# A change to a kernel

A Trainium2 kernel in Tile. Each change is traced through the code before it is run; then its result is given, and at the end why.

## The inputs

From the reference program:

~~~python
D_MODEL = 1024
BATCH = 1
SEQ = 1024
DEPTH = 1
GRID_W = 64
CTX_LEN = 256
N_MIXERS = 2
M_HEADS = 4
M_DV = D_MODEL // M_HEADS
M_DK = M_DV // 2
M_CHUNK = 128
M_PROJ = 2 * M_HEADS * M_DK + 2 * M_HEADS * M_DV + 4 * M_HEADS
F_GROUPS = 8
F_GROUP_DIM = D_MODEL // F_GROUPS
FFN_DIM = 2816
CONV_W = 3
EPS = 1e-6
kernel_name = "hybrid_mlstm_fourier_dit_block"
_drawn_inputs = setup_inputs
def setup_inputs(seed: int = 0) -> dict:
    key = jax.random.key(seed)
    ks = jax.random.split(key, 24)
    D, F = D_MODEL, FFN_DIM
    NA = (DEPTH + N_MIXERS - 1) // N_MIXERS
    NB = DEPTH // N_MIXERS
    nrm = jax.random.normal
    x = nrm(ks[0], (BATCH, SEQ, D), jnp.float32)
    c = nrm(ks[1], (BATCH, D), jnp.float32)
    ctx = nrm(ks[2], (BATCH, CTX_LEN, D), jnp.float32)
    c_ctx = nrm(ks[3], (D,), jnp.float32)
    ada_w = nrm(ks[4], (DEPTH, D, 6 * D), jnp.float32) * D ** -0.5
    ada_b = 0.02 * nrm(ks[5], (DEPTH, 6 * D), jnp.float32)
    pre_mix_g = 1.0 + 0.05 * nrm(ks[6], (DEPTH, D), jnp.float32)
    post_mix_g = 1.0 + 0.05 * nrm(ks[7], (DEPTH, D), jnp.float32)
    pre_ffn_g = 1.0 + 0.05 * nrm(ks[8], (DEPTH, D), jnp.float32)
    post_ffn_g = 1.0 + 0.05 * nrm(ks[9], (DEPTH, D), jnp.float32)
    ffn_up_w = nrm(ks[10], (DEPTH, D, 2 * F), jnp.float32) * D ** -0.5
    ffn_conv_w = nrm(ks[11], (DEPTH, CONV_W, F), jnp.float32) * CONV_W ** -0.5
    ffn_conv_b = 0.02 * nrm(ks[12], (DEPTH, F), jnp.float32)
    ffn_down_w = nrm(ks[13], (DEPTH, F, D), jnp.float32) * F ** -0.5
    m_in_w = nrm(ks[14], (NA, D, M_PROJ), jnp.float32) * D ** -0.5
    lin_b = 0.02 * nrm(ks[15], (NA, M_PROJ - 4 * M_HEADS), jnp.float32)
    f_base = jnp.linspace(3.0, 6.0, M_HEADS, dtype=jnp.float32)
    gn = 0.1 * nrm(ks[16], (NA, 4, M_HEADS), jnp.float32)
    gate_b = gn + jnp.stack([jnp.zeros_like(f_base), f_base, jnp.zeros_like(f_base), f_base])[None]
    m_in_b = jnp.concatenate([lin_b, gate_b.reshape(NA, 4 * M_HEADS)], axis=-1)
    m_norm_g = 1.0 + 0.05 * nrm(ks[17], (NA, M_HEADS * M_DV), jnp.float32)
    m_out_w = nrm(ks[18], (NA, M_HEADS * M_DV, D), jnp.float32) * (M_HEADS * M_DV) ** -0.5
    f_out_w = nrm(ks[19], (NB, D, D), jnp.float32) * D ** -0.5
    f_out_b = 0.02 * nrm(ks[20], (NB, D), jnp.float32)
    return {"x": x, "c": c, "ctx": ctx, "c_ctx": c_ctx,
            "ada_w": ada_w, "ada_b": ada_b,
            "pre_mix_g": pre_mix_g, "post_mix_g": post_mix_g,
            "pre_ffn_g": pre_ffn_g, "post_ffn_g": post_ffn_g,
            "ffn_up_w": ffn_up_w, "ffn_conv_w": ffn_conv_w, "ffn_conv_b": ffn_conv_b,
            "ffn_down_w": ffn_down_w,
            "m_in_w": m_in_w, "m_in_b": m_in_b, "m_norm_g": m_norm_g, "m_out_w": m_out_w,
            "f_out_w": f_out_w, "f_out_b": f_out_b}
def setup_inputs(seed=0):
    import zlib
    import numpy as np
    out = dict(_drawn_inputs(seed))
    spreads = {}
    factors = {'ffn_conv_b': 7.751}
    for name, (base, spread) in spreads.items():
        noise = np.random.default_rng([zlib.crc32(name.encode()), seed]).standard_normal(out[name].shape)
        drawn = base * np.exp(spread * noise) if base else spread * noise
        out[name] = __import__('jax').numpy.asarray(drawn.astype(out[name].dtype))
    for name, factor in factors.items():
        out[name] = (out[name] * factor).astype(out[name].dtype)
    return out
~~~

## The kernel

This version passes the check below. Parts that the changes do not touch are left out, as marked.

~~~python
from contextlib import ExitStack
import concourse.bass as bass
import concourse.tile as tile
from concourse import bass_utils, mybir
from concourse.masks import make_identity
from concourse._compat import with_exitstack
F32 = mybir.dt.float32
F32R = mybir.dt.float32r
AF = mybir.ActivationFunctionType
ALU = mybir.AluOpType
AX = mybir.AxisListType
P = 128
D = 1024
T = 1024
TC = 256
H = 4
DK = 128
DV = 256
VA = DV + 2
F = 2816
KT = D // P
NF = F // P
NCH = T // P
NJ = NCH + 2
GW = 64
EPS = 1e-6
NEG = -1.0e30
U_Q, U_K, U_O = 0, 4, 8
U_V = 16
U_OUT = U_V + 6
U_UP = U_OUT + 8
U_DN = U_UP + 2 * NF
N_UNITS = U_DN + NF
C_ADAB = 0
C_QB, C_KB, C_OB = 48, 52, 56
C_NG = 64
C_PREMIX, C_POSTMIX, C_PREFFN, C_POSTFFN = 72, 80, 88, 96
C_CW = 104
C_CB = C_CW + 3 * NF
N_COLS = C_CB + NF
@with_exitstack
def kernel_body(
# ... lines 43 to 53 stand in the diff
):
# ... lines 55 to 61 stand in the diff
    PS = psum.tile([P, 8, 512], F32, name="PS")
    O_QKV = (0, 4884)
    O_CB = O_QKV[1] + 4884
# ... lines 65 to 77 stand in the diff
    make_identity(nc, ident)
    ones = const.tile([P, 1], F32, name="ones")
    dve.memset(ones, 1.0)
    mhalf = const.tile([P, 4], F32, name="mhalf")
    dve.memset(mhalf, -0.5)
    cols = const.tile([P, N_COLS], F32, name="cols")
    nc.sync.dma_start(cols, cols_in)
    mask = const.tile([P, 2, P], F32, name="mask")
    dve.memset(mask, 0.0)
    pool.affine_select(mask[:, 0], mask[:, 0], pattern=[[1, P]], compare_op=ALU.is_ge,
                       fill=NEG, base=0, channel_multiplier=-1)
    pool.affine_select(mask[:, 1], mask[:, 1], pattern=[[-1, P]], compare_op=ALU.is_ge,
                       fill=NEG, base=0, channel_multiplier=1)
    qkb = const.tile([P, 4], F32, name="qkb")
    KS = DK ** -0.5
    dve.tensor_scalar(qkb, cols[:, C_KB:C_KB + 4], KS, None, op0=ALU.mult)
    A1 = const.tile([P, 2, KT], F32, name="A1")
    B1 = const.tile([P, 2, KT], F32, name="B1")
    A2 = const.tile([P, KT], F32, name="A2")
    B2 = const.tile([P, KT], F32, name="B2")
# ... lines 98 to 124 stand in the diff
        pe.matmul(o, lh, rl, start=False, stop=False)
        pe.matmul(o, ll, rh, start=False, stop=last)
    def mtile_k(bank, un, kt, t0, n, first, last):
        hi, lo = un
        mm3(PS[:, bank, :n],
            (hi[:, kt * P:(kt + 1) * P], lo[:, kt * P:(kt + 1) * P]),
            (xT(kt, 0, t0, n), xT(kt, 1, t0, n)), first, last)
    def q_ap(h, t0, n):
        o = O_QKV[h % 2]
        return a(o + t0, n)
    def k_ap(h, t0, n):
        o = O_QKV[h % 2] + 1024
        return a(o + t0, n)
    def v_ap(h):
        o = O_QKV[h % 2] + 2304
        return a(o, NJ * VA).rearrange("p (c v) -> p c v", v=VA)
    def evac_q(h, bank, t0, n):
# ... lines 142 to 169 stand in the diff
        s = accs[:, 0:1] if which == 0 else accs[:, 2:3]
        t = accs[:, 1:2] if which == 0 else accs[:, 3:4]
        ada_unit(2 * kt, which, s)
        ada_unit(2 * kt + 1, which, t)
        dve.scalar_tensor_tensor(s, s, cols[:, C_ADAB + 2 * kt:C_ADAB + 2 * kt + 1], ones,
# ... lines 175 to 206 stand in the diff
        return acc_i[0]
    B_TR, B_S, B_NUM, B_DC = 3, 4, 5, 7
    GT = const.tile([P, NJ, 16], F32, name="GT")
# ... lines 210 to 216 stand in the diff
    def v_chunk(h, vu, n, c):
        bank = acc_bank()
        for kt in range(KT):
            (hi, lo), o = vu[kt]
            mm3(PS[:, bank, :n],
                (xT(kt, 0, c * P, P), xT(kt, 1, c * P, P)),
                (hi[:, o:o + n], lo[:, o:o + n]), kt == 0, kt == KT - 1)
        dve.tensor_tensor(v_ap(h)[:, c, 0:DV], PS[:, bank, :DV], vb[:, :DV], op=ALU.add)
        if h == 0:
            j = c - 8 if c >= 8 else c + 2
            dve.tensor_tensor(GT[:, j], PS[:, bank, DV:272], vb[:, DV:272], op=ALU.add)
    def load_vb(h):
        nc.sync.dma_start(vb[:, :DV], vbias_in[:, h * DV:(h + 1) * DV].broadcast_to([P, DV]))
# ... lines 230 to 248 stand in the diff
            if not rest:
                return
            u = rest.pop(0)
            i = u - 16
            ada_unit(u, 0, accs[:, 4 + i:5 + i])
            if not rest:
                b = cols[:, C_ADAB + 16:C_ADAB + 48]
                r = accs[:, 4:36]
                dve.tensor_tensor(r, r, b, op=ALU.add)
                dve.tensor_copy(B2, accs[:, 4:12])
                dve.scalar_tensor_tensor(A2, accs[:, 12:20], 1.0, cols[:, C_PREFFN:C_PREFFN + KT],
# ... lines 260 to 275 stand in the diff
    a_t = const.tile([P, P], F32, name="a_t")
    def g4(t):
        return t.rearrange("p (d r) -> p d r", d=2)[:, :, :40].rearrange("p d (h j) -> p d h j", h=4)
    gtmp = [O_BC + i * P for i in range(14)]
    cum = a(gtmp[0], 2 * P).rearrange("p (d t) -> p d t", d=2)
    dve.tensor_scalar(cum, mask, 1.0, None, op0=ALU.add)
    dve.tensor_scalar(cum, cum, 0.0, None, op0=ALU.max)
    LI, FF, E1, LF, BB, ML, MM, CMR, CMT, Z1, Z2 = [a(o, P) for o in gtmp[2:13]]
    for t in (LI, FF, u_t):
        dve.memset(t, 0.0)
    for t, o in ((LI, 0), (FF, 4)):
        g = g4(t)
        dve.tensor_copy(g[:, 0], GT[:, :, o:o + 4].rearrange("p j h -> p h j"))
        dve.tensor_copy(g[:, 1, :, 0:2], GT[:, 1::-1, 8 + o:12 + o].rearrange("p j h -> p h j"))
        dve.tensor_copy(g[:, 1, :, 2:], GT[:, 9:1:-1, 8 + o:12 + o].rearrange("p j h -> p h j"))
    dve.scalar_tensor_tensor(E1, FF, -1.0, FF, op0=ALU.mult, op1=ALU.min)
    act.activation(E1, E1, AF.Exp)
    act.activation(E1, E1, AF.Ln, bias=1.0)
    dve.scalar_tensor_tensor(LF, FF, 0.0, E1, op0=ALU.min, op1=ALU.subtract)
    gb = PS[:, B_TR]
    for d in range(2):
        pe.matmul(gb[:, d * 64:(d + 1) * 64], cum[:, d], LF[:, d * 64:(d + 1) * 64], start=True, stop=True)
    pe.matmul(gb[:, 128:256], ones.broadcast_to([P, P]), LF, start=True, stop=True)
    dve.tensor_copy(BB, gb[:, 0:128])
    dve.tensor_copy(Z1, gb[:, 128:256])
    dve.tensor_tensor(u_t, LI, BB, op=ALU.subtract)
    pe.transpose(gb[:, 0:128], u_t, ident)
# ... lines 303 to 309 left out
    pe.transpose(gb[:, 0:128], CMR, ident)
    pe.matmul(gb[:, 128:256], cml.broadcast_to([P, P]), ident, start=True, stop=True)
    dve.tensor_copy(CMT, gb[:, 0:128])
    dve.tensor_copy(E1, gb[:, 128:256])
    dve.tensor_scalar(g4(E1)[:, :, :, 0], g4(E1)[:, :, :, 0], 0.0, None, op0=ALU.max)
    dve.memset(LF, 0.0)
    dve.memset(g4(LF)[:, :, :, 0], NEG)
    dve.tensor_copy(g4(LF)[:, 0, :, 1:], g4(Z1)[:, 0, :, :9])
    dve.tensor_copy(g4(LF)[:, 1, :, 1:], g4(Z1)[:, 1, :, :9])
    dve.tensor_tensor_scan(ML, LF, E1, 0.0, op0=ALU.add, op1=ALU.max)
    dve.memset(MM, 0.0)
    for d in range(2):
        dve.tensor_tensor(g4(MM)[:, d, :, 1:], g4(ML)[:, d, :, :9], g4(Z1)[:, d, :, :9], op=ALU.add)
    dve.tensor_tensor(a_t, MM, ML, op=ALU.subtract)
    dve.tensor_tensor(ws_t, u_t, ML, op=ALU.subtract)
    dve.tensor_tensor(CMT, CMT, MM, op=ALU.max)
    dve.tensor_tensor(Z1, MM, CMT, op=ALU.subtract)
    dve.scalar_tensor_tensor(fl_t, BB, -1.0, CMT, op0=ALU.mult, op1=ALU.subtract)
    act.activation(a_t, a_t, AF.Exp)
    act.activation(ws_t, ws_t, AF.Exp)
    act.activation(fl_t, fl_t, AF.Exp)
    act.activation(Z1, Z1, AF.Exp)
    pe.transpose(gb[:, 0:128], CMT, ident)
    pe.transpose(gb[:, 128:256], Z1, ident)
    mw = a(O_BC + 2048, 2 * P)
# ... lines 335 to 343 stand in the diff
            c = j + 8 if j < 2 else j - 2
        else:
            c = 9 - j
        ctr[0] += 1
        kp = wk(1024 + (ctr[0] % 3) * P, P)
        col = 64 * d + 10 * h + j
        pe.transpose(PS[:, B_TR, :P], k_ap(h, c * P, P), ident)
        act.activation(kp, PS[:, B_TR, :P], AF.Copy, scale=ws_t[:, col:col + 1])
        pe.matmul(PS[:, B_DC, :257], kp, v_ap(h)[:, c, :257], start=True, stop=True)
        if src is None:
            dve.tensor_copy(dst, PS[:, B_DC, :257])
        else:
            dve.scalar_tensor_tensor(dst, src, a_t[:, col:col + 1], PS[:, B_DC, :257],
                                     op0=ALU.mult, op1=ALU.add)
    def cb(i):
        return a(O_CB + i * VA, 257)
    def cf(i):
        return a(O_CF + (i % 2) * VA, 257)
    bci = [0]
    def mlstm(h):
        bc = []
        for half in range(2):
            o = O_BC + (bci[0] % 2) * 2048
            bci[0] += 1
            t = a(o, 2048).rearrange("p (d j m t) -> p d j m t", d=2, j=4, m=2)
            bc.append(t)
        def load_bc(half):
            t = bc[half]
            for d in range(2):
                j0 = (2 + 4 * half) if d == 0 else (6 - 4 * half)
                r0 = 64 * d + 10 * h + j0
# ... lines 375 to 386 stand in the diff
        for j in range(2, 9):
            i = 9 - j
            state_step(h, 1, j, cb(i), cb(i - 1))
        state_step(h, 0, 0, None, cf(0))
        state_step(h, 0, 1, cf(0), cf(1))
        load_bc(1)
        for i in range(NCH):
            half, sl = i // 4, i % 4
            t = bc[half]
            slots = (sl, 3 - sl)
            cst = (cf(i + 1), cb(i))
            E = wk((i % 2) * 512, 256).rearrange("p (d t) -> p d t", d=2)
            sT = wk((i % 2) * 512 + 256, 256).rearrange("p (d t) -> p d t", d=2)
            colj = (10 * h + 2 + i, 64 + 10 * h + 9 - i)
            pe.matmul(PS[:, B_S, :P], k_ap(h, i * P, P), q_ap(h, i * P, P), start=True, stop=True)
            for d in range(2):
                act.activation(E[:, d], t[:, d, slots[d], 0], AF.Exp, bias=u_t[:, colj[d]:colj[d] + 1])
            dve.tensor_tensor(sT, E, PS[:, B_S:B_S + 1, :P].broadcast_to([P, 2, P]), op=ALU.mult)
            for d in range(2):
                pe.matmul(PS[:, B_NUM + d, :257], t[:, d, slots[d], 1], cst[d], start=True, stop=False)
            for d in range(2):
                pe.matmul(PS[:, B_NUM + d, :257], sT[:, d], v_ap(h)[:, i, :257], start=False, stop=True)
            if i < NCH - 1:
                state_step(h, 0, 2 + i, cf(i + 1), cf(i))
            den = PS[:, B_NUM:B_NUM + 2, 256]
            r = st[:, 32 + 4 * (i % 2):34 + 4 * (i % 2)]
            step = colj[1] - colj[0]
# ... lines 414 to 463 stand in the diff
        for c in range(2):
            for j in range(4):
                ct = 4 * c + j
# ... lines 467 to 569 stand in the diff
        return aTs[f][:, lo]
    pair = [0]
    def ffn_up(f):
        bg = (pair[0] % 4) * 2
        pair[0] += 1
        for s, b in ((0, bg), (1, bg + 1)):
            hi, lo = unit(w[U_UP + 2 * f + s])
            for kt in range(KT):
                mm3(PS[:, b], (hi[:, kt * P:(kt + 1) * P], lo[:, kt * P:(kt + 1) * P]),
                    (x2(kt, 0), x2(kt, 1)), kt == 0, kt == KT - 1)
        gc = FB[:, f % 2]
        cw = [cols[:, C_CW + t * NF + f:C_CW + t * NF + f + 1] for t in range(3)]
        act.activation(gc, PS[:, bg], AF.Identity, scale=cw[1], bias=cols[:, C_CB + f:C_CB + f + 1])
        g3 = PS[:, bg].rearrange("p (r t) -> p r t", t=GW)
        c3 = gc.rearrange("p (r t) -> p r t", t=GW)
        dve.scalar_tensor_tensor(c3[:, :, 1:], g3[:, :, :GW - 1], cw[0], c3[:, :, 1:], op0=ALU.mult, op1=ALU.add)
        dve.scalar_tensor_tensor(c3[:, :, :GW - 1], g3[:, :, 1:], cw[2], c3[:, :, :GW - 1], op0=ALU.mult, op1=ALU.add)
        act.activation(gc, gc, AF.Silu)
        af = FB[:, 2 + f % 2]
        dve.tensor_tensor(af, gc, PS[:, bg + 1], op=ALU.mult)
        split(aT(f, 0), aT(f, 1), af)
    for half in range(2):
# ... lines 592 to 608 stand in the diff
    wi = g["m_in_w"][0]
    bi = g["m_in_b"][0]
    def col(v):
        return v.reshape(-1, P).T
    def mt(m):
        return m.reshape(KT, P, P).transpose(1, 0, 2).reshape(P, KT * P)
    units = []
    for base, n in ((0, 4), (512, 4), (2048, 8)):
        for i in range(n):
            units.append(mt(wi[:, base + i * P:base + (i + 1) * P]))
    for h in range(1, H):
        for hf in range(2):
            m = wi[hf * 512:(hf + 1) * 512, 1024 + h * DV:1024 + (h + 1) * DV]
            units.append(m.reshape(4, P, DV).transpose(1, 0, 2).reshape(P, 1024))
    def ku(m):
        return m.reshape(2, P, 512).transpose(1, 0, 2).reshape(P, 1024)
    wo = g["m_out_w"][0]
    for ch in range(2):
        for k in range(4):
            units.append(ku(wo[k * 256:(k + 1) * 256, ch * 512:(ch + 1) * 512]))
    up = g["ffn_up_w"][0]
    for f in range(NF):
        units.append(mt(up[:, F + f * P:F + (f + 1) * P]))
        units.append(mt(up[:, f * P:(f + 1) * P]))
    dn = g["ffn_down_w"][0]
    for ch in range(2):
# ... lines 635 to 640 stand in the diff
    for i, (k0, k1) in enumerate(((0, 3), (3, 6), (6, 8))):
        wv0[i, :, :(k1 - k0) * 272] = wv[k0:k1].transpose(1, 0, 2).reshape(P, -1)
    aw = g["ada_w"][0].T.reshape(6, KT, P, D)
    ab = g["ada_b"][0].reshape(6, KT, P)
    order = []
    for kt in range(KT):
        order += [(1, kt), (0, kt)]
    for part in (3, 4, 2, 5):
        order += [(part, kt) for kt in range(KT)]
    ada = np.stack([aw[p_, k] for p_, k in order])
    adab = np.stack([ab[p_, k] for p_, k in order], axis=1)
    cw = g["ffn_conv_w"][0]
    cols = np.concatenate(
        [adab, col(bi[0:512]), col(bi[512:1024]), col(bi[2048:3072]), col(g["m_norm_g"][0]),
         col(g["pre_mix_g"][0]), col(g["post_mix_g"][0]), col(g["pre_ffn_g"][0]), col(g["post_ffn_g"][0]),
# ... lines 656 to 666 stand in the diff
    import concourse.tile as _tile
    from concourse import mybir as _mybir
    from concourse.bass_utils import run_bass_kernel_spmd as _run
    packed = _pack(inputs)
    nc = _bacc.Bacc("TRN2", target_bir_lowering=False, num_devices=1)
    arrays, args = {}, []
    for name in _ARGS:
        v = _np.ascontiguousarray(packed[name])
        arrays[f"in_{name}_dram"] = v
        args.append(nc.dram_tensor(f"in_{name}_dram", v.shape, _mybir.dt.from_np(v.dtype), kind="ExternalInput").ap())
    args.append(nc.dram_tensor("out_0_dram", (T, D), F32, kind="ExternalOutput").ap())
    with _tile.TileContext(nc) as tc:
        kernel_body(tc, *args)
    r = _run(nc, [arrays], core_ids=[0])
    got = r.results[0]["out_0_dram"]
    return got.reshape(1, T, D)
~~~

## The check

Each version is built for the chip and then run in the instruction-level simulator with its race detector on. The run must end, and the outputs must be finite and agree with the reference within bounds. A version can fail by a data race, a semaphore race, a deadlock, NaN or inf, wrong values, a read of memory that it has not written, or a refusal by the build. The simulator fills memory that was never written with NaN and refuses most reads of bytes that still belong to an earlier tile. Tile gives a tile its slot at its first write; tiles of one tag take their slots in the order in which the code first writes them, while other ready work may be reordered; a deadlock over slots is found when the kernel is built.

## Change 1, to the kernel above

~~~diff
--- before.py
+++ after.py
@@ -43,11 +43,15 @@
     ctx: ExitStack,
     tc: tile.TileContext,
     x: bass.AP,
+    x_perm: bass.AP,
+    xT_in: bass.AP,
     ctx_in: bass.AP,
+    ctxT_in: bass.AP,
     crow: bass.AP,
     ada: bass.AP,
     cols_in: bass.AP,
     vbias_in: bass.AP,
+    wp0: bass.AP,
     wv0: bass.AP,
     w: bass.AP,
     out: bass.AP,
@@ -55,7 +59,7 @@
     nc = tc.nc
     pe, act, dve, pool = nc.tensor, nc.scalar, nc.vector, nc.gpsimd
     const = ctx.enter_context(tc.tile_pool(name="const", bufs=1))
-    wraw = ctx.enter_context(tc.tile_pool(name="wraw", bufs=4))
+    wraw = ctx.enter_context(tc.tile_pool(name="wraw", bufs=3))
     whl = ctx.enter_context(tc.tile_pool(name="whl", bufs=3))
     psum = ctx.enter_context(tc.tile_pool(name="psum", bufs=1, space=bass.MemoryType.PSUM))
     dram = ctx.enter_context(tc.tile_pool(name="dram", bufs=1, space=bass.MemoryType.DRAM))
@@ -65,13 +69,14 @@
     O_CF = O_CB + NCH * VA
     O_BC = O_CF + 2 * VA
     O_WK = O_BC + 2 * 2048
-    N_MIX = O_WK + 3328
+    N_MIX = O_WK + 4736
     mixer = ExitStack()
-    xpool = ExitStack()
+    left = ExitStack()
     MIX = mixer.enter_context(
         tc.tile_pool(name="mix", bufs=1, side="right", reuse_waits="tile")).tile([P, N_MIX], F32, name="MIX")
-    XT = xpool.enter_context(
-        tc.tile_pool(name="xt", bufs=1, side="left", reuse_waits="tile")).tile([P, KT * 2560], F32R, name="XT")
+    lpool = left.enter_context(tc.tile_pool(name="lpool", bufs=1, side="left", reuse_waits="tile"))
+    XT = [lpool.tile([P, KT, 2, 512], F32R, name=f"XT{i}", tag=f"half{i}") for i in range(2)]
+    XTC = lpool.tile([P, KT, 2, 256], F32R, name="XTC", tag="ctx")
     def a(off, n):
         return MIX[:, off:off + n]
     ident = const.tile([P, P], F32, name="ident")
@@ -98,27 +103,29 @@
     G12 = const.tile([P, 2, KT], F32, name="G12")
     accs = const.tile([P, 64], F32, name="accs")
     st = const.tile([P, 64], F32, name="st")
-    hsp = dram.tile([T, D], F32, name="hsp")
+    hsp = dram.tile([2, D, 512], F32, name="hsp")
     osp = dram.tile([KT, 2, P, 512], F32, name="osp")
-    x1sp = dram.tile([T, D], F32, name="x1sp")
+    x1sp = dram.tile([2, 4, P, D], F32, name="x1sp")
+    x2sp = dram.tile([2, D, 512], F32, name="x2sp")
     mwsp = dram.tile([P, 2 * P], F32, name="mwsp")
     def load_raw(src, n=1024):
         raw = wraw.tile([P, 1024], F32, name="raw")
         nc.sync.dma_start(raw[:, :n], src)
         return raw
-    def unit(src, n=1024):
+    def unit(src, n=1024, eng=dve):
         raw = load_raw(src, n)
         hi = whl.tile([P, 1024], F32R, name="whi")
         lo = whl.tile([P, 1024], F32R, name="wlo")
         act.copy(hi[:, :n], raw[:, :n])
-        dve.tensor_tensor(lo[:, :n], raw[:, :n], hi.bitcast(F32)[:, :n], op=ALU.subtract)
+        eng.tensor_tensor(lo[:, :n], raw[:, :n], hi.bitcast(F32)[:, :n], op=ALU.subtract)
         return hi, lo
     def xT(kt, lo, t0, n):
-        o = kt * 2560 + lo * 1280 + t0
-        return XT[:, o:o + n]
-    def split(dst_hi, dst_lo, src):
+        if t0 >= T:
+            return XTC[:, kt, lo, t0 - T:t0 - T + n]
+        return XT[t0 // 512][:, kt, lo, t0 % 512:t0 % 512 + n]
+    def split(dst_hi, dst_lo, src, eng=dve):
         act.copy(dst_hi, src)
-        dve.tensor_tensor(dst_lo, src, dst_hi.bitcast(F32), op=ALU.subtract)
+        eng.tensor_tensor(dst_lo, src, dst_hi.bitcast(F32), op=ALU.subtract)
     def mm3(o, lhs, rhs, first, last):
         (lh, ll), (rh, rl) = lhs, rhs
         pe.matmul(o, lh, rh, start=first, stop=False)
@@ -142,28 +149,45 @@
         act.activation(q_ap(h, t0, n), PS[:, bank, :n], AF.Identity, bias=cols[:, C_QB + h:C_QB + h + 1])
     def evac_k(h, bank, t0, n):
         act.activation(k_ap(h, t0, n), PS[:, bank, :n], AF.Identity, bias=qkb[:, h:h + 1], scale=KS)
-    O_SILX = O_WK + 2304
+    O_V0 = O_QKV[0] + 2304
     O_V1 = O_QKV[1] + 2304
-    O_SILC = O_V1 + 1024
-    O_XN = O_CB
-    sil = [a(O_SILX, 1024), a(O_SILC, 1024)]
+    sil = [a(O_WK + 3712, 1024), a(O_V1, 1024)]
+    RS = a(O_WK, T + TC)
+    crow_sb = [a(O_QKV[0] + i * 1024, 1024)[0:1] for i in range(2)]
+    onesrow = const.tile([1, P], F32, name="onesrow")
+    dve.memset(onesrow, 1.0)
     for i in range(2):
-        nc.sync.dma_start(sil[i], crow[i:i + 1].broadcast_to([P, 1024]))
-    for i in range(2):
-        act.activation(sil[i], sil[i], AF.Silu)
-    def xn(i):
-        return a(O_XN + i * 1024, 1024)
+        nc.sync.dma_start(crow_sb[i], crow[i:i + 1])
+        act.activation(crow_sb[i], crow_sb[i], AF.Silu)
+    def bcast_sil(i, bank):
+        for c in range(2):
+            sl = slice(c * 512, (c + 1) * 512)
+            pe.matmul(PS[:, bank + c], onesrow, crow_sb[i][:, sl], start=True, stop=True)
+            act.copy(sil[i][:, sl], PS[:, bank + c])
+    bcast_sil(0, 4)
+    bcast_sil(1, 4)
     def rstd_of(dst, ssum, n, width=1):
         dve.tensor_scalar(dst, ssum, 1.0 / n, EPS, op0=ALU.mult, op1=ALU.add)
         pool.tensor_tensor(dst, dst, mhalf[:, :width], op=ALU.pow)
-    junk_p = O_V1
-    def norm_tile(slot, src, s):
-        nc.sync.dma_start(xn(slot), src)
-        act.activation(a(junk_p, 1024), xn(slot), AF.Square, accum_out=st[:, s:s + 1])
-        rstd_of(st[:, s:s + 1], st[:, s:s + 1], D)
-        dve.tensor_scalar(xn(slot), xn(slot), st[:, s:s + 1], None, op0=ALU.mult)
+    def stat(i, src):
+        xs = a(x_slots[i], 1024)
+        nc.sync.dma_start(xs, src)
+        act.activation(xs, xs, AF.Square, accum_out=st[:, i:i + 1])
+        rstd_of(st[:, i:i + 1], st[:, i:i + 1], D)
+    def stat_rows(s0, n, bank):
+        for i in range(n):
+            pe.matmul(PS[:, bank, i * P:(i + 1) * P], st[:, s0 + i:s0 + i + 1].broadcast_to([P, P]), ident,
+                      start=True, stop=True)
+        act.copy(RS[:, s0 * P:(s0 + n) * P], PS[:, bank, :n * P])
+    ada_i = [0]
+    ada_slots = []
     def ada_unit(u, which, dst):
-        raw = load_raw(ada[u])
+        if ada_slots:
+            ada_i[0] += 1
+            raw = a(ada_slots[ada_i[0] % len(ada_slots)], 1024)
+            nc.sync.dma_start(raw, ada[u])
+        else:
+            raw = load_raw(ada[u])
         dve.scalar_tensor_tensor(raw, raw, 1.0, sil[which], op0=ALU.mult, op1=ALU.mult,
                                  accum_out=dst)
     def ada_mix(kt, which):
@@ -175,32 +199,46 @@
                                  op0=ALU.add, op1=ALU.add)
         dve.tensor_tensor(A1[:, which, kt:kt + 1], s, cols[:, C_PREMIX + kt:C_PREMIX + kt + 1], op=ALU.mult)
         dve.tensor_tensor(B1[:, which, kt:kt + 1], t, cols[:, C_ADAB + 2 * kt + 1:C_ADAB + 2 * kt + 2], op=ALU.add)
-    for i in range(NCH):
-        norm_tile(i, x[i * P:(i + 1) * P, :], i)
-    def make_xT(kt, which, half, bank, tmp):
-        n, t0, base = (512, half * 512, half * 4) if which == 0 else (256, 1024, 0)
-        for j in range(n // P):
-            pe.transpose(PS[:, bank, j * P:(j + 1) * P], xn(base + j)[:, kt * P:(kt + 1) * P], ident)
-        tm = a(tmp, n)
-        act.activation(tm, PS[:, bank, :n], AF.Identity, scale=A1[:, which, kt:kt + 1], bias=B1[:, which, kt:kt + 1])
-        split(xT(kt, 0, t0, n), xT(kt, 1, t0, n), tm)
-    first_units = []
+    xs_i = [0]
+    def make_xT(kt, which, t0, n, src, slots):
+        xs_i[0] += 1
+        xt = a(slots[xs_i[0] % len(slots)], n)
+        nc.sync.dma_start(xt, src)
+        dve.scalar_tensor_tensor(xt, xt, A1[:, which, kt:kt + 1], RS[:, t0:t0 + n], op0=ALU.mult, op1=ALU.mult)
+        tm = a(O_WK + T + TC + (xs_i[0] % 2) * 512, n)
+        act.activation(tm, xt, AF.Identity, bias=B1[:, which, kt:kt + 1])
+        split(xT(kt, 0, t0, n), xT(kt, 1, t0, n), tm, pool)
+    oi = [0]
+    def evac_o(ft, off=3712):
+        def f(bank, t0, n):
+            oi[0] += 1
+            ob = a(O_WK + off + (oi[0] % 2) * 512, 512)
+            act.activation(ob.rearrange("p (q c r) -> p c q r", q=4, c=4),
+                           PS[:, bank].rearrange("p (c q r) -> p c q r", c=4, q=4),
+                           AF.Identity, bias=cols[:, C_OB + ft:C_OB + ft + 1])
+            act.dma_start(osp[ft, t0 // 512], ob)
+        return f
+    x_slots = [O_CB, O_CB + 1024, O_WK + 2688, O_WK + 1408,
+               O_CB, O_CB + 1024, O_BC, O_BC + 1024, O_BC + 2048, O_BC + 3072]
+    ada_slots[:] = [O_BC, O_BC + 1024, O_BC + 2048, O_BC + 3072]
+    ada_mix(0, 0)
+    for i in range(4):
+        stat(i, x[i * P:(i + 1) * P, :])
+    stat_rows(0, 4, 7)
     for kt in range(KT):
-        ada_mix(kt, 0)
-        if kt < 3:
-            first_units.append(unit(w[(U_Q, U_K, U_Q + 1)[kt]]))
-        for half in range(2):
-            make_xT(kt, 0, half, 6 + half, O_V1 + half * 512)
-        if kt < 2:
-            continue
-        for kk in ([0, 1, 2] if kt == 2 else [kt]):
-            for ui in range(3):
-                for half in range(2):
-                    mtile_k(2 * ui + half, first_units[ui], kk, half * 512, 512, kk == 0, kk == KT - 1)
-    for half in range(2):
-        evac_q(0, half, half * 512, 512)
-        evac_k(0, 2 + half, half * 512, 512)
-        evac_q(1, 4 + half, half * 512, 512)
+        if kt:
+            ada_mix(kt, 0)
+        make_xT(kt, 0, 0, 512, xT_in[kt, :, 0:512], [O_V0 + i * 512 for i in range(3)])
+        hi, lo = unit(wp0[kt])
+        for m in range(8):
+            mm3(PS[:, m], (hi[:, m * P:(m + 1) * P], lo[:, m * P:(m + 1) * P]),
+                (xT(kt, 0, 0, 512), xT(kt, 1, 0, 512)), kt == 0, kt == KT - 1)
+    evac_q(0, 0, 0, 512)
+    evac_k(0, 1, 0, 512)
+    evac_q(1, 2, 0, 512)
+    evac_k(1, 3, 0, 512)
+    for m in range(4):
+        evac_o(m, 2688)(4 + m, 0, 512)
     acc_i = [0]
     def acc_bank():
         acc_i[0] = (acc_i[0] + 1) % 3
@@ -210,7 +248,7 @@
     vb = const.tile([P, 272], F32, name="vb")
     def v_units(h):
         if h == 0:
-            us = [unit(wv0[0][:, :816], 816), unit(wv0[1][:, :816], 816), unit(wv0[2][:, :544], 544)]
+            us = [unit(wv0[0][:, :816], 816), unit(wv0[1][:, :816], 816, pool), unit(wv0[2][:, :544], 544, pool)]
             return [(us[kt // 3], (kt % 3) * 272) for kt in range(KT)], 272
         us = [unit(w[U_V + 2 * (h - 1)]), unit(w[U_V + 2 * (h - 1) + 1])]
         return [(us[kt // 4], (kt % 4) * 256) for kt in range(KT)], 256
@@ -230,19 +268,6 @@
         if h == 0:
             nc.sync.dma_start(vb[:, DV:272], vbias_in[:, D:D + 16].broadcast_to([P, 16]))
         dve.memset(v_ap(h)[:, :, DV:VA], 1.0)
-    load_vb(0)
-    vu0, nv0 = v_units(0)
-    for c in range(4):
-        v_chunk(0, vu0, nv0, c)
-    for i in range(2):
-        norm_tile(i, ctx_in[i * P:(i + 1) * P, :], 8 + i)
-    for c in range(4, NCH):
-        v_chunk(0, vu0, nv0, c)
-    for kt in range(KT):
-        ada_mix(kt, 1)
-        make_xT(kt, 1, 0, 6 + kt % 2, O_V1 + (kt % 2) * 512)
-    for c in (8, 9):
-        v_chunk(0, vu0, nv0, c)
     rest = list(range(16, 48))
     def ada_rest(n):
         for _ in range(n):
@@ -260,16 +285,47 @@
                                          op0=ALU.add, op1=ALU.mult)
                 dve.tensor_tensor(G12[:, 0], accs[:, 20:28], cols[:, C_POSTMIX:C_POSTMIX + KT], op=ALU.mult)
                 dve.tensor_tensor(G12[:, 1], accs[:, 28:36], cols[:, C_POSTFFN:C_POSTFFN + KT], op=ALU.mult)
-    def mtile(idx, evac, blocks):
-        un = unit(w[idx])
+    def mtile(idx, evac, blocks, eng=dve):
+        un = unit(w[idx], 1024, eng)
         for t0, n in blocks:
             bank = acc_bank()
             for kt in range(KT):
                 mtile_k(bank, un, kt, t0, n, kt == 0, kt == KT - 1)
             evac(bank, t0, n)
     LAT = [(0, 512), (512, 512)]
+    LAT0 = [(0, 512)]
+    LAT1 = [(512, 512)]
+    YT, HS = [], []
     CTX = [(1024, 256)]
-    mtile(U_K, lambda b, t0, n: evac_k(0, b, t0, n), CTX)
+    load_vb(0)
+    vu0, nv0 = v_units(0)
+    for i in range(4, 8):
+        stat(i, x[i * P:(i + 1) * P, :])
+    for c in range(4):
+        v_chunk(0, vu0, nv0, c)
+    stat_rows(4, 4, B_TR)
+    v1_slots = [O_V1 + 1024 + i * 512 for i in range(3)]
+    for kt in range(KT):
+        make_xT(kt, 0, 512, 512, xT_in[kt, :, 512:1024], v1_slots)
+    pass
+    for i in range(2):
+        stat(8 + i, ctx_in[i * P:(i + 1) * P, :])
+    for c in range(4, NCH):
+        v_chunk(0, vu0, nv0, c)
+    stat_rows(8, 2, B_TR)
+    mtile(U_Q, lambda b, t0, n: evac_q(0, b, t0, n), LAT1, pool)
+    pass
+    for kt in range(KT):
+        if kt in (2, 4, 6, 7) and [4, 5, 6, 7]:
+            f = [4, 5, 6, 7][{2: 0, 4: 1, 6: 2, 7: 3}[kt]] if {2: 0, 4: 1, 6: 2, 7: 3}[kt] < 4 else None
+            if f is not None:
+                mtile(U_O + f, evac_o(f, 2688), LAT0, pool)
+        ada_mix(kt, 1)
+        make_xT(kt, 1, 1024, 256, ctxT_in[kt], v1_slots)
+    for c in (8, 9):
+        v_chunk(0, vu0, nv0, c)
+    mtile(U_K, lambda b, t0, n: evac_k(0, b, t0, n), LAT1 + CTX, pool)
+    ada_slots.clear()
     u_t = const.tile([P, P], F32, name="u_t")
     ws_t = const.tile([P, P], F32, name="ws_t")
     fl_t = const.tile([P, P], F32, name="fl_t")
@@ -335,9 +391,12 @@
     dve.tensor_scalar(mw[:, 0:128], gb[:, 0:128], -1.0, None, op0=ALU.mult)
     dve.tensor_copy(mw[:, 128:256], gb[:, 128:256])
     pool.dma_start(mwsp, mw)
-    hss = const.tile([P, NCH, H], F32, name="hss")
+    hss = const.tile([P, H, NCH], F32, name="hss")
     def wk(o, n):
         return a(O_WK + o, n)
+    def hbuf(g):
+        return wk(1408 + (g % 5) * 256, 256)
+    HT = wk(2688, 1024).rearrange("p (b c r) -> p b c r", b=8, c=4)
     ctr = [0]
     def state_step(h, d, j, src, dst):
         if d == 0:
@@ -375,12 +434,12 @@
                 src = mwsp[r0:r0 + 4].rearrange("(o r) m -> o (r m)", o=1).broadcast_to([P, 1024])
                 nc.sync.dma_start(t[:, d].rearrange("p j m t -> p (j m t)"), src)
             for d in range(2):
-                pool.tensor_tensor(t[:, d, :, 0], t[:, d, :, 0],
+                dve.tensor_tensor(t[:, d, :, 0], t[:, d, :, 0],
                                    mask[:, d:d + 1].broadcast_to([P, 4, P]), op=ALU.add)
                 qv = q_ap(h, half * 512, 512).rearrange("p (c t) -> p c t", c=4)
                 if d == 1:
                     qv = qv[:, ::-1]
-                pool.tensor_tensor(t[:, d, :, 1], t[:, d, :, 1], qv, op=ALU.mult)
+                dve.tensor_tensor(t[:, d, :, 1], t[:, d, :, 1], qv, op=ALU.mult)
         load_bc(0)
         state_step(h, 1, 0, None, cf(0))
         state_step(h, 1, 1, cf(0), cb(7))
@@ -414,50 +473,65 @@
             dve.tensor_tensor(r, den, fl_t[:, colj[0]:colj[1] + 1:step], op=ALU.max)
             dve.scalar_tensor_tensor(r, den, -1.0, r, op0=ALU.mult, op1=ALU.max)
             dve.reciprocal(r, r)
-            hb = wk(1408 + (i % 3) * 256, 256)
+            hb = hbuf(h * NCH + i)
             act.activation(hb, PS[:, B_NUM, :256], AF.Copy, scale=r[:, 0:1])
             dve.scalar_tensor_tensor(hb, PS[:, B_NUM + 1, :256], r[:, 1:2], hb, op0=ALU.mult, op1=ALU.add)
-            act.activation(E.rearrange("p d t -> p (d t)"), hb, AF.Square, accum_out=hss[:, i, h:h + 1])
-            pool.dma_start(hsp[i * P:(i + 1) * P, h * DV:(h + 1) * DV], hb)
-    oi = [0]
-    def evac_o(ft):
-        def f(bank, t0, n):
-            oi[0] += 1
-            ob = wk(2304 + (oi[0] % 2) * 512, 512)
-            act.activation(ob, PS[:, bank], AF.Identity, bias=cols[:, C_OB + ft:C_OB + ft + 1])
-            pool.dma_start(osp[ft, t0 // 512], ob)
-        return f
+            act.activation(E.rearrange("p d t -> p (d t)"), hb, AF.Square, accum_out=hss[:, h, i:i + 1])
+            if sl == 3:
+                s = hss[:, h, i - 3:i + 1]
+                rstd_of(s, s, DV, 4)
+                for c in range(4):
+                    hb = hbuf(h * NCH + i - 3 + c)
+                    dve.tensor_scalar(hb, hb, s[:, c:c + 1], None, op0=ALU.mult)
+                    dve.transpose(HT[:, :, c], hb)
+            if sl == 3:
+                for q in range(4):
+                    dst = hsp[half, h * DV:(h + 1) * DV, q * P:(q + 1) * P]
+                    act.dma_start(dst.rearrange("(b f) t -> f b t", f=32),
+                                   HT[q * 32:(q + 1) * 32].rearrange("p b c r -> p b (c r)"))
     def proj(h):
         if h > 1:
             mtile(U_Q + h, lambda b, t0, n: evac_q(h, b, t0, n), LAT)
-            ada_rest(2)
-        mtile(U_K + h, lambda b, t0, n: evac_k(h, b, t0, n), LAT + CTX)
-        ada_rest(8)
+        else:
+            mtile(U_Q + h, lambda b, t0, n: evac_q(h, b, t0, n), LAT1)
+        ada_rest(2 if h > 1 else 0)
+        mtile(U_K + h, lambda b, t0, n: evac_k(h, b, t0, n), (LAT if h > 1 else LAT1) + CTX)
+        ada_rest(2)
         load_vb(h)
         vu, nv = v_units(h)
         for c in range(10):
             v_chunk(h, vu, nv, c)
-            ada_rest(3)
+            ada_rest(1)
     for h in range(H):
         mlstm(h)
         if h < H - 1:
             proj(h + 1)
         else:
+            YT.append(lpool.tile([P, KT, 2, 512], F32R, name="YT0", tag="half0"))
+            HS.append(lpool.tile([P, 2, 2, 2, 512], F32, name="HS", tag="ctx"))
             for ft in range(KT):
-                mtile(U_O + ft, evac_o(ft), LAT)
+                mtile(U_O + ft, evac_o(ft), LAT1)
+    def yT(half, ft, lo):
+        return YT[half][:, ft, lo]
+    def make_yT(half):
+        for f2 in range(KT // 2):
+            hn, sg = HS[0][:, f2 % 2, 0], HS[0][:, f2 % 2, 1]
+            nc.sync.dma_start(hn, hsp[half, f2 * 256:(f2 + 1) * 256].rearrange("(e p) t -> p e t", p=P))
+            nc.sync.dma_start(sg, osp[2 * f2:2 * f2 + 2, half].rearrange("e p t -> p e t"))
+            act.activation(sg, sg, AF.Sigmoid)
+            for e in range(2):
+                ft = 2 * f2 + e
+                dve.scalar_tensor_tensor(hn[:, e], hn[:, e], cols[:, C_NG + ft:C_NG + ft + 1], sg[:, e],
+                                         op0=ALU.mult, op1=ALU.mult)
+                split(yT(half, ft, 0), yT(half, ft, 1), hn[:, e])
+    make_yT(0)
+    YT.append(lpool.tile([P, KT, 2, 512], F32R, name="YT1", tag="half1"))
     mixer.close()
-    xpool.close()
-    mout = ExitStack()
-    ypool = mout.enter_context(tc.tile_pool(name="ypool", bufs=1, side="left", reuse_waits="tile"))
-    YT = ypool.tile([P, 2 * KT * 1024], F32R, name="YT")
-    HN = ypool.tile([P, 4, 512], F32, name="HN")
-    SG = ypool.tile([P, 2, 512], F32, name="SG")
-    YF = ypool.tile([P, 2, 512], F32, name="YF")
-    G1 = ypool.tile([P, D], F32, name="G1")
     fpool = ctx.enter_context(tc.tile_pool(name="fpool", bufs=1, side="right", reuse_waits="tile"))
     YB = fpool.tile([P, 4, D], F32, name="YB")
     XL = fpool.tile([P, 2, D], F32, name="XL")
     FB = fpool.tile([P, 4, 512], F32, name="FB")
+    G1 = fpool.tile([P, D], F32, name="G1")
     G2 = fpool.tile([P, D], F32, name="G2")
     X2 = fpool.tile([P, KT * 1024], F32R, name="X2")
     for g, o in ((0, G1), (1, G2)):
@@ -467,103 +541,84 @@
                 pe.matmul(PS[:, 4 + c, j * P:(j + 1) * P], G12[:, g, ct:ct + 1].broadcast_to([P, P]), ident,
                           start=True, stop=True)
             act.copy(o[:, c * 512:(c + 1) * 512], PS[:, 4 + c])
-    def yT(half, ft, lo):
-        o = half * 8192 + ft * 1024 + lo * 512
-        return YT[:, o:o + 512]
     def yb(i):
         return YB[:, i]
-    hrs = const.tile([P, NCH, H], F32, name="hrs")
-    sg_i = [0]
-    def make_yT(half):
-        for q in range(4):
-            i = half * 4 + q
-            rstd_of(hrs[:, i], hss[:, i], DV, 4)
-        for fh in range(2):
-            tiles = []
-            for q in range(4):
-                i = half * 4 + q
-                t = HN[:, q]
-                nc.sync.dma_start(t, hsp[i * P:(i + 1) * P, fh * 512:(fh + 1) * 512])
-                for hh in range(2):
-                    h = fh * 2 + hh
-                    dve.tensor_scalar(t[:, hh * DV:(hh + 1) * DV], t[:, hh * DV:(hh + 1) * DV],
-                                      hrs[:, i, h:h + 1], None, op0=ALU.mult)
-                tiles.append(t)
-            for f4 in range(4):
-                ft = fh * 4 + f4
-                sg_i[0] += 1
-                sg = SG[:, sg_i[0] % 2]
-                nc.sync.dma_start(sg, osp[ft, half])
-                act.activation(sg, sg, AF.Sigmoid)
-                bank = 4 + sg_i[0] % 4
+    def out_gemm(units, nk, lhs, ss, grow, finish, last=False):
+        nu = nk // 2
+        def block(un, k0, q, ch):
+            hi, lo = un
+            for kk in range(2):
+                k = k0 + kk
+                mm3(PS[:, 4 * ch + q], (lhs(k, 0)[:, q * P:(q + 1) * P], lhs(k, 1)[:, q * P:(q + 1) * P]),
+                    (hi[:, kk * 512:(kk + 1) * 512], lo[:, kk * 512:(kk + 1) * 512]), k == 0, k == nk - 1)
+        for ch in range(2):
+            tail = 3 if (last and ch == 1) else 0
+            for u in range(nu - tail):
+                un = unit(w[units + ch * nu + u])
                 for q in range(4):
-                    pe.transpose(PS[:, bank, q * P:(q + 1) * P], tiles[q][:, f4 * P:(f4 + 1) * P], ident)
-                yf = YF[:, sg_i[0] % 2]
-                dve.scalar_tensor_tensor(yf, PS[:, bank], cols[:, C_NG + ft:C_NG + ft + 1], sg,
-                                         op0=ALU.mult, op1=ALU.mult)
-                split(yT(half, ft, 0), yT(half, ft, 1), yf)
-    def out_gemm(units, nk, kper, lhs, ss, after):
-        for ch in range(2):
-            for k0 in range(0, nk, kper):
-                hi, lo = unit(w[units + (ch * nk + k0) // kper])
-                for kk in range(kper):
-                    k = k0 + kk
-                    for q in range(4):
-                        mm3(PS[:, 4 * ch + q],
-                            (lhs(k, 0)[:, q * P:(q + 1) * P], lhs(k, 1)[:, q * P:(q + 1) * P]),
-                            (hi[:, kk * 512:(kk + 1) * 512], lo[:, kk * 512:(kk + 1) * 512]),
-                            k == 0, k == nk - 1)
+                    block(un, 2 * u, q, ch)
+            if tail:
+                uns = [unit(w[units + ch * nu + u]) for u in range(nu - tail, nu)]
+                for q in range(4):
+                    for i, un in enumerate(uns):
+                        block(un, 2 * (nu - tail + i), q, ch)
+                    finish(q)
+            elif ch == 1:
+                for q in range(4):
+                    finish(q)
             if ch == 0:
                 for q in range(4):
                     act.activation(yb(q)[:, 512:], PS[:, q], AF.Square, accum_out=ss[:, q:q + 1])
-                    dve.tensor_copy(yb(q)[:, :512], PS[:, q])
-            after(ch)
-    def post_norm(ss, grow, res, finish):
-        for q in range(4):
-            xl = XL[:, q % 2]
-            nc.sync.dma_start(xl, res(q))
-            act.activation(yb(q)[:, 512:], PS[:, 4 + q], AF.Square, accum_out=ss[:, 4 + q:5 + q])
-            s = ss[:, q:q + 1]
-            dve.tensor_tensor(s, s, ss[:, 4 + q:5 + q], op=ALU.add)
-            rstd_of(s, s, D)
-            dve.scalar_tensor_tensor(yb(q)[:, 512:], PS[:, 4 + q], s, grow[:, 512:], op0=ALU.mult, op1=ALU.mult)
-            dve.scalar_tensor_tensor(yb(q)[:, :512], yb(q)[:, :512], s, grow[:, :512], op0=ALU.mult, op1=ALU.mult)
-            dve.tensor_tensor(yb(q), yb(q), xl, op=ALU.add)
-            finish(q)
+                    dve.tensor_scalar(ss[:, q:q + 1], ss[:, q:q + 1], D * EPS, None, op0=ALU.add)
+                    dve.tensor_tensor(yb(q)[:, :512], PS[:, q], grow[:, :512], op=ALU.mult)
+    def post_norm(q, ss, grow, res):
+        xl = XL[:, q % 2]
+        res(xl)
+        act.activation(yb(q)[:, 512:], PS[:, 4 + q], AF.Square, accum_out=ss[:, 4 + q:5 + q])
+        s = ss[:, 4 + q:5 + q]
+        dve.tensor_scalar(s, s, ss[:, q:q + 1], 1.0 / D, op0=ALU.add, op1=ALU.mult)
+        pool.tensor_tensor(s, s, mhalf[:, 0:1], op=ALU.pow)
+        dve.scalar_tensor_tensor(yb(q)[:, 512:], PS[:, 4 + q], s, grow[:, 512:], op0=ALU.mult, op1=ALU.mult)
+        dve.scalar_tensor_tensor(yb(q)[:, :512], yb(q)[:, :512], s, xl[:, :512], op0=ALU.mult, op1=ALU.add)
+        dve.tensor_tensor(yb(q)[:, 512:], yb(q)[:, 512:], xl[:, 512:], op=ALU.add)
     ss_m = const.tile([P, 8], F32, name="ss_m")
     rs2 = const.tile([P, NCH], F32, name="rs2")
     def x2(kt, lo):
         o = kt * 1024 + lo * 512
         return X2[:, o:o + 512]
-    def scale_rows(q, i):
-        dve.tensor_scalar(yb(q), yb(q), rs2[:, i:i + 1], None, op0=ALU.mult)
-    def make_xT2():
-        for kt in range(KT):
-            bank = 4 + kt % 4
-            for q in range(4):
-                pe.transpose(PS[:, bank, q * P:(q + 1) * P], yb(q)[:, kt * P:(kt + 1) * P], ident)
-            tm = FB[:, kt % 2]
-            act.activation(tm, PS[:, bank], AF.Identity, scale=A2[:, kt:kt + 1], bias=B2[:, kt:kt + 1])
-            split(x2(kt, 0), x2(kt, 1), tm)
+    def make_xT2(half):
+        for k2 in range(KT // 2):
+            t = FB[:, 2 * (k2 % 2):2 * (k2 % 2) + 2]
+            nc.sync.dma_start(t, x2sp[half, k2 * 256:(k2 + 1) * 256].rearrange("(e p) t -> p e t", p=P))
+            for e in range(2):
+                kt = 2 * k2 + e
+                act.activation(t[:, e], t[:, e], AF.Identity, scale=A2[:, kt:kt + 1], bias=B2[:, kt:kt + 1])
+                split(x2(kt, 0), x2(kt, 1), t[:, e], pool if half == 0 else dve)
+    stage = []
     def mixer_out(half):
         def finish(q):
+            if not stage:
+                stage.append(lpool.tile([P, 32, 4, 32], F32, name="TS", tag="half0"))
+            TS = stage[0]
+            post_norm(q, ss_m, G1, lambda t: nc.sync.dma_start(t, x_perm[half, q]))
             i = half * 4 + q
-            pool.dma_start(x1sp[i * P:(i + 1) * P], yb(q))
-            act.activation(FB[:, 2:4].rearrange("p a b -> p (a b)"), yb(q), AF.Square, accum_out=rs2[:, i:i + 1])
+            pool.dma_start(x1sp[half, q], yb(q))
+            xn = HS[0][:, q % 2].rearrange("p a b t -> p (a b t)")[:, :1024]
+            act.activation(xn, yb(q), AF.Square, accum_out=rs2[:, i:i + 1])
             rstd_of(rs2[:, i:i + 1], rs2[:, i:i + 1], D)
-            if half == 0:
-                scale_rows(q, i)
-        def after(ch):
-            if ch == 1:
-                post_norm(ss_m, G1, lambda q: x[(half * 4 + q) * P:(half * 4 + q + 1) * P], finish)
-                if half == 0:
-                    make_xT2()
-        out_gemm(U_OUT, KT, 2, lambda k, lo: yT(half, k, lo), ss_m, after)
-    make_yT(0)
+            act.activation(xn, yb(q), AF.Copy, scale=rs2[:, i:i + 1])
+            dve.transpose(TS[:, :, q], xn)
+            if q == 3:
+                for c in range(4):
+                    dst = x2sp[half, :, c * P:(c + 1) * P]
+                    act.dma_start(dst.rearrange("(b f) t -> f b t", f=32),
+                                  TS[c * 32:(c + 1) * 32].rearrange("p b q r -> p b (q r)"))
+        out_gemm(U_OUT, KT, lambda k, lo: yT(half, k, lo), ss_m, G1, finish)
     make_yT(1)
     mixer_out(0)
+    make_xT2(0)
     mixer_out(1)
-    mout.close()
+    left.close()
     apool = ctx.enter_context(tc.tile_pool(name="apool", bufs=1, side="left", reuse_waits="tile"))
     aTs = [apool.tile([P, 2, 512], F32R, name=f"aT{f}") for f in range(NF)]
     def aT(f, lo):
@@ -592,17 +647,15 @@
         for f in range(NF):
             ffn_up(f)
         if half == 0:
-            for q in range(4):
-                nc.sync.dma_start(yb(q), x1sp[(4 + q) * P:(5 + q) * P])
-                scale_rows(q, 4 + q)
-            make_xT2()
+            make_xT2(1)
         def finish(q, half=half):
             i = half * 4 + q
+            def res(t):
+                for k in range(4):
+                    nc.sync.dma_start(t[k * 32:(k + 1) * 32], x1sp[half, k, q * 32:(q + 1) * 32])
+            post_norm(q, ss_m, G2, res)
             pool.dma_start(out[i * P:(i + 1) * P], yb(q))
-        def after(ch, half=half, finish=finish):
-            if ch == 1:
-                post_norm(ss_m, G2, lambda q: x1sp[(half * 4 + q) * P:(half * 4 + q + 1) * P], finish)
-        out_gemm(U_DN, NF, 2, aT, ss_m, after)
+        out_gemm(U_DN, NF, aT, ss_m, G2, finish, last=half == 1)
 def _pack(inp):
     import numpy as np
     g = {k: np.asarray(v) for k, v in inp.items()}
@@ -635,6 +688,8 @@
         for k in range(NF // 2):
             units.append(ku(dn[k * 256:(k + 1) * 256, ch * 512:(ch + 1) * 512]))
     w = np.stack(units)
+    wp0 = np.concatenate([wi[:, 0:128], wi[:, 512:640], wi[:, 128:256], wi[:, 640:768], wi[:, 2048:2560]],
+                         axis=1).reshape(KT, P, 1024)
     wv = np.concatenate([wi[:, 1024:1024 + DV], wi[:, 3072:3088]], axis=1)
     wv = wv.reshape(KT, P, 272)
     wv0 = np.zeros((3, P, 816), np.float32)
@@ -656,11 +711,14 @@
          col(cw[0]), col(cw[1]), col(cw[2]), col(g["ffn_conv_b"][0])], axis=1)
     vbias = np.concatenate([bi[1024:2048], bi[3072:3088]])[None]
     return {
-        "x": g["x"][0], "ctx_in": g["ctx"][0],
+        "x": g["x"][0],
+        "x_perm": g["x"][0].reshape(2, 4, 4, 32, D).transpose(0, 2, 1, 3, 4).reshape(2, 4, P, D),
+        "xT_in": g["x"][0].T.reshape(KT, P, T),
+        "ctx_in": g["ctx"][0], "ctxT_in": g["ctx"][0].T.reshape(KT, P, TC),
         "crow": np.stack([g["c"][0], g["c_ctx"]]),
-        "ada": ada, "cols_in": cols, "vbias_in": vbias, "wv0": wv0, "w": w,
+        "ada": ada, "cols_in": cols, "vbias_in": vbias, "wp0": wp0, "wv0": wv0, "w": w,
     }
-_ARGS = ["x", "ctx_in", "crow", "ada", "cols_in", "vbias_in", "wv0", "w"]
+_ARGS = ["x", "x_perm", "xT_in", "ctx_in", "ctxT_in", "crow", "ada", "cols_in", "vbias_in", "wp0", "wv0", "w"]
 def kernel(**inputs):
     import numpy as _np
     import concourse.bacc as _bacc
~~~

### Trace

1. Hunks, in order.
 - Signature: `x_perm`, `xT_in`, `ctxT_in`, `wp0` added.
 - `wraw` goes from 4 to 3 bufs; `whl` stays at 3. `N_MIX` grows by 1408 words.
 - `XT` becomes tiles under tags `half0`, `half1`, `ctx`.
 - `hsp`, `x1sp` reshaped, `x2sp` new; `unit`/`split` take an engine.
 - Start: `onesrow`, `bcast_sil` (banks 4, 5), `stat`, `stat_rows` (banks 7, 3), `ada_slots`, a new `make_xT`, a first pass on all 8 banks from `wp0`.
 - Head 0: `v_chunk` calls now interleave with `mtile(U_Q...)` and `mtile(U_O + f...)`.
 - mLSTM: `hss` layout, `hbuf`, `HT`, `dve.transpose`, permuted stores.
 - Tail: `make_yT`, `out_gemm`, `post_norm`, `make_xT2`, `mixer_out`, FFN residual.
 - `_pack`: `wp0`, `x_perm`, transposed inputs.

2. Does SBUF still hold everything while the mixer lives?
 - `N_MIX`: O_CB 9768, O_CF 11832, O_BC 12348, O_WK 16444, total 21180 words = 84720 B.
 - Left pool: 32768 + 32768 + 16384 = 81920 B. `wraw` 12288 B, `whl` 3 x 2 x 4096 = 24576 B. Subtotal 203504 B.
 - The printed const tiles come to: cols 768, mask 1024, ident 512, GT 640, vb 1088, three gate tiles 1536, a_t 512, onesrow 512, accs and st 512, hss 128, and about 360 of small ones. That is about 7600 B.
 - The sum is about 211100 B. The Trainium skill's SBUF page gives about 208 KiB usable, 212992 B. It fits by under 2 KiB; the left-out lines may add a small tile.

3. Are the startup bytes written before they are read?
 - `crow_sb` (words 0 to 2047, partition 0) is loaded, passed through Silu, then multiplied by `onesrow`, which is memset; `act.copy(sil[i][:, sl], PS[:, bank + c])` fills `sil`.
 - `sil[0]` is O_WK+3712..4736, the end of the tile. `sil[1]` is 7188..8212; `v1_slots` start at 8212 and end at 9748, below 9768.
 - `RS` is WK 0..1280 and `tm` is 1280..2304. `stat(3)` at WK 1408 overlaps `tm`, but inside one tile with program-order dependencies.

4. First pass: `wp0` columns are q0, k0, q1, k1, o0..o3. Banks 0 to 3 go to `evac_q(0)`, `evac_k(0)`, `evac_q(1)`, `evac_k(1)`, and banks 4 to 7 to `evac_o(0..3)`. The order agrees with `_pack`. Three `whl` slots rotate through eight units, each finished within its own `kt` trip, so slots come back. At the end of the loop nothing in `whl` is needed again.

5. How long do the head-0 V units live? `v_units(0)` runs `us = [unit(wv0[0]...), unit(wv0[1]..., pool), unit(wv0[2]..., pool)]`. Each `unit` writes one `whi` and one `wlo`. With `bufs=3`, those three occupy every slot of both tags. `v_chunk` reads all three (`vu[kt]`, kt // 3 = 0, 1, 2) for every c. The last reads are in the line `for c in (8, 9): v_chunk(0, vu0, nv0, c)`, so no slot is released before the matmuls of c = 9.

6. Does the changed order ask for another slot before c = 9? Between c = 7 and c = 8 stand `mtile(U_Q, ..., LAT1, pool)` and, for kt = 2, 4, 6, 7, `mtile(U_O + f, evac_o(f, 2688), LAT0, pool)`. Each begins with `un = unit(w[idx], 1024, eng)`, a fourth `whi`/`wlo`. The first write of the U_Q `whi` must therefore wait for the release of `us[0]`, which needs the c = 9 matmuls. In the earlier code only `norm_tile`, `ada_mix` and `make_xT` stood between c = 3 and c = 9, and none of them calls `unit`.

7. Could the scheduler escape by moving c = 8 and 9 ahead of the mtiles? Their inputs do not need the mtiles: XTC comes from `make_xT(kt, 1, ...)`, and `ada_mix` uses `ada_slots`. PSUM decides it. `acc_bank` counts from 0:
 - c = 0..3 take banks 1, 2, 0, 1; c = 4..7 take 2, 0, 1, 2.
 - U_Q takes bank 0; U_O+4 takes 1, U_O+5 takes 2, U_O+6 takes 0, U_O+7 takes 1.
 - c = 8 takes bank 2, c = 9 takes bank 0.

 `PS` is one permanent tile, so accesses to a bank keep program order. The matmuls of c = 8 into bank 2 must follow the evacuation of U_O+5 from bank 2, and those of c = 9 into bank 0 must follow U_O+6 there, itself behind U_Q there. Every one of those needs its `unit`.

8. The cycle: U_Q's `whi` write waits for the release of `us[0]`; that release waits for the c = 9 matmuls; those wait on bank 0 for the evacuations of U_Q and U_O+6; those wait for U_Q's `whi`. `us[1]` and `us[2]` do not help, since they too are read at c = 9 and slots of a tag are taken in code order. No reordering breaks this, and it is met while slots are assigned at build.

9. Remaining places, briefly.
 - `rest` has 32 units; `ada_rest` offers 12 + 14 + 14 = 40, so `sil[0]` is dead before the default `evac_o` offset 3712 overwrites it.
 - `hbuf` has five buffers for four live chunks.
 - Permutation: `HT` stores token c*128 + q*32 + r at column q*128 + c*32 + r, as `evac_o` and `x_perm` do. `TS` restores natural order, and the FFN `res` gathers `x1sp[half, k, q * 32:...]` to match.
 - `post_norm` gives (ss_q + D*EPS + ss_4+q)/D to the power -0.5, as intended.
 - `TS` under `half0` is first written after the last YT0 read, since with `last` False `finish` follows all blocks.
 - The final `out_gemm` holds three units in `uns` and `finish` requests none, so that one closes.

10. Weighing: the layouts and arithmetic hold as far as printed, and the space is tight but adds up. The slot cycle of steps 5 to 8 is certain on every schedule and precedes any run. The forecast is a deadlock over `whl` slots, found when the kernel is built.

Verdict before the run: it deadlocks (chance of passing: 4 in 100).

### Result

The version deadlocked.

~~~text
DeadlockException: Deadlock detected!
Tile whi_801 (needed by I-803, InstTensorCopy from kernel.py::119) is waiting for a slot of tag 'whi' (without tag= or offset=, a tile's tag is its name) of pool 'whl' (bufs=3); all of that tag's slots are held by whi_503, whi_509, whi_515.
Tile raw_966 (needed by I-967, InstDMACopy from kernel.py::113) is waiting for a slot of tag 'raw' (without tag= or offset=, a tile's tag is its name) of pool 'wraw' (bufs=3); all of that tag's slots are held by raw_799, raw_854, raw_910.
Tile HS_3372 (needed by I-3630, InstDMACopy from kernel.py::520) is waiting for a slot of tag 'ctx' of pool 'lpool' (bufs=1); all of that tag's slots are held by XTC_79.
If the tiles on a line above must be live at the same time, raise bufs= for their tag or give some of them another tag.
  line 736, in kernel: with _tile.TileContext(nc) as tc:
~~~

## Trying a fix

Steps 5 to 8 found this: `whi_801` is the U_Q unit, and `whi_503`, `whi_509`, `whi_515` are the three head-0 V units. The `raw` and `HS` lines follow from it. A fresh `v_units(0)` before c = 8 lets the first set go after c = 7.

~~~diff
--- before.py
+++ after.py
@@ -323,4 +323,5 @@
         ada_mix(kt, 1)
         make_xT(kt, 1, 1024, 256, ctxT_in[kt], v1_slots)
+    vu0, nv0 = v_units(0)
     for c in (8, 9):
         v_chunk(0, vu0, nv0, c)
~~~

The last reads of the first V set become those of c = 7, so U_Q and the four U_O units rotate through the three `whl` slots. The second set follows them and is released after c = 9, before U_K. It adds three loads and splits but no tile bytes, and the values are the same. `YT0`, `HS` and `TS` take their slots after the last reads of the earlier tiles. The tight SBUF total already got as far as slot assignment; a fault hidden in the rewritten tail is the remaining risk. Chance of passing: 85 in 100.

The patched version passed the check.

The run confirms that the second `v_units(0)` cures the fault and that none shows behind it in the check; the patched version was not run on a chip. The SBUF total and the rewritten tail pass too. It keeps the U_Q and U_O work between chunks 7 and 8, and pays with three repeated loads and splits. Moving those mtiles behind chunk 9 would be another place to mend; no run tried that.

## Why change 1 failed

A slot goes back only when every accessor of its tile is done; that is how Tile releases tiles. When live tiles fill a tag, at least one of them must therefore have its last use before the next request in code order, unless that use can run earlier. Here all three are read until chunk 9. Here the reused banks of `PS` forbid that. Before the change the stretch between the V units' load and chunk 9 asked for `raw` tiles but for no `whi` or `wlo`.

On a chip. The build stops while the instructions are being ordered, so no program exists and nothing reaches a chip.

On a chip. The build stops while the instructions are being ordered, so no program exists and nothing reaches a chip.

The trace in hindsight. The forecast of a deadlock was right, and steps 5 to 8 decided it. The bank list of step 7, recounted, holds.

Other sums recounted: 9768, 21180 words, 203504 B, and 40 offers for 32 `rest` units. Step 2 rested partly on left-out lines; the patched version keeps these pools and passes, so that doubt is settled. The layout checks of step 9 were not run in the failing version; the patched version keeps those lines.

To carry over. When a change puts requests for tiles of a tag between the first and last use of other tiles of that tag, count the live tiles against `bufs`. If they fill it, check whether the last use of one of them can run earlier, or whether its other dependencies, such as reused PSUM banks, put it behind the new request.
